# A change to a kernel

A Trainium2 kernel in Tile for eight cores. Each change is traced through the code before it is run; then its result is given, and at the end why.

## The reference

~~~python
import math
import jax, jax.numpy as jnp
from jax import lax
import numpy as np
D_MODEL = 1024
BATCH = 1
SEQ = 512
DEPTH = 1
N_META = 16
ATTN_HEADS = 4
ATTN_HEAD_DIM = 64
ATTN_VALUE_DIM = 2 * ATTN_HEAD_DIM
ATTN_WIDTH = ATTN_HEADS * ATTN_VALUE_DIM
CONV_WIDTH = D_MODEL - ATTN_WIDTH
CONV_K = 3
MIX_WIDTH = ATTN_WIDTH + CONV_WIDTH
IN_PROJ_WIDTH = 3 * ATTN_WIDTH + 3 * CONV_WIDTH
N_EXPERTS = 16
EC_CAPACITY_FACTOR = 2
D_FF_EXPERT = 2 * D_MODEL
ROPE_THETA = 10000.0
Q_BLOCK = 128
NORM_EPS = 1e-6
kernel_name = "hymba_diffattn_shortconv_ec_moe"
def rms_norm(x, g):
    xf = x.astype(jnp.float32)
    y = xf * lax.rsqrt(jnp.mean(xf * xf, axis=-1, keepdims=True) + NORM_EPS)
    return (y * g.astype(jnp.float32)).astype(x.dtype)
def rope_tables(n):
    d = ATTN_HEAD_DIM
    inv_freq = ROPE_THETA ** (-jnp.arange(0, d, 2, dtype=jnp.float32) / d)
    ang = jnp.arange(n, dtype=jnp.float32)[:, None] * inv_freq[None, :]
    ang = jnp.concatenate([ang, ang], axis=-1)
    return jnp.cos(ang), jnp.sin(ang)
def apply_rope(x, cos, sin):
    half = x.shape[-1] // 2
    x1, x2 = x[..., :half], x[..., half:]
    rot = jnp.concatenate([-x2, x1], axis=-1)
    return (x * cos + rot * sin).astype(x.dtype)
def diff_attention_group(q, k, v, lq1, lk1, lq2, lk2, subln_g, lam_init, cos, sin):
    B, L, _ = q.shape
    Lp = cos.shape[0]
    H, d = ATTN_HEADS, ATTN_HEAD_DIM
    pad = Lp - L
    q = jnp.pad(q.reshape(B, L, H, 2, d), ((0, 0), (0, pad), (0, 0), (0, 0), (0, 0)))
    k = jnp.pad(k.reshape(B, L, H, 2, d), ((0, 0), (0, pad), (0, 0), (0, 0), (0, 0)))
    v = jnp.pad(v.reshape(B, L, H, 2 * d), ((0, 0), (0, pad), (0, 0), (0, 0)))
    q = apply_rope(q.transpose(0, 2, 3, 1, 4), cos, sin)
    k = apply_rope(k.transpose(0, 2, 3, 1, 4), cos, sin)
    v32 = v.transpose(0, 2, 1, 3).astype(jnp.float32)
    lam = (jnp.exp(jnp.sum(lq1.astype(jnp.float32) * lk1.astype(jnp.float32)))
           - jnp.exp(jnp.sum(lq2.astype(jnp.float32) * lk2.astype(jnp.float32)))
           + lam_init)
    key_valid = jnp.arange(Lp) < L
    scale = d ** -0.5
    n_blk = Lp // Q_BLOCK
    qb = jnp.moveaxis(q.reshape(B, H, 2, n_blk, Q_BLOCK, d), 3, 0)
    def one_block(qi):
        s = jnp.einsum('bhiqd,bhikd->bhiqk', qi, k,
                       preferred_element_type=jnp.float32) * scale
        s = jnp.where(key_valid, s, jnp.finfo(jnp.float32).min)
        p = jax.nn.softmax(s, axis=-1)
        a = p[:, :, 0] - lam * p[:, :, 1]
        return jnp.einsum('bhqk,bhkv->bhqv', a, v32)
    o = lax.map(one_block, qb)
    o = o.transpose(1, 0, 3, 2, 4).reshape(B, Lp, H, 2 * d)[:, :L]
    o = rms_norm(o, subln_g) * (1.0 - lam_init)
    return o.reshape(B, L, ATTN_WIDTH).astype(q.dtype)
def centred_depthwise_conv(u, w):
    L = u.shape[1]
    half = CONV_K // 2
    up = jnp.pad(u, ((0, 0), (half, half), (0, 0)))
    return sum(w[j] * up[:, j:j + L] for j in range(CONV_K))
def expert_choice_ffn(h, w_router, w_gate, w_up, w_down):
    B, L, D = h.shape
    cap = EC_CAPACITY_FACTOR * L // N_EXPERTS
    def one_group(hs):
        logits = jnp.einsum('ld,de->le', hs, w_router, preferred_element_type=jnp.float32)
        aff = jax.nn.softmax(logits, axis=-1)
        g, idx = lax.top_k(aff.T, cap)
        xg = hs[idx]
        a = jnp.einsum('ecd,edf->ecf', xg, w_gate)
        u = jnp.einsum('ecd,edf->ecf', xg, w_up)
        y = jnp.einsum('ecf,efd->ecd', jax.nn.silu(a) * u, w_down)
        y = y * g[..., None].astype(y.dtype)
        out = jnp.zeros((L, D), y.dtype).at[idx.reshape(-1)].add(y.reshape(-1, D))
        return out.astype(hs.dtype)
    return lax.map(one_group, h)
def setup_float32(seed: int = 0) -> dict:
    key = jax.random.key(0)
    ks = jax.random.split(key, 20)
    f32 = jnp.float32
    nrm = lambda k, shape, s: jax.random.normal(k, shape, f32) * s
    gain = lambda k, shape: 1.0 + 0.02 * jax.random.normal(k, shape, f32)
    return {
        "x": nrm(ks[0], (BATCH, SEQ, D_MODEL), 1.0),
        "meta_tokens": nrm(ks[1], (N_META, D_MODEL), 1.0),
        "mix_norm_g": gain(ks[2], (DEPTH, D_MODEL)),
        "w_in": nrm(ks[3], (DEPTH, D_MODEL, IN_PROJ_WIDTH), D_MODEL ** -0.5),
        "conv_w": nrm(ks[4], (DEPTH, CONV_K, CONV_WIDTH), CONV_K ** -0.5),
        "lambda_q1": nrm(ks[5], (DEPTH, ATTN_HEAD_DIM), 0.1),
        "lambda_k1": nrm(ks[6], (DEPTH, ATTN_HEAD_DIM), 0.1),
        "lambda_q2": nrm(ks[7], (DEPTH, ATTN_HEAD_DIM), 0.1),
        "lambda_k2": nrm(ks[8], (DEPTH, ATTN_HEAD_DIM), 0.1),
        "attn_subln_g": gain(ks[9], (DEPTH, ATTN_VALUE_DIM)),
        "w_out": nrm(ks[10], (DEPTH, MIX_WIDTH, D_MODEL), MIX_WIDTH ** -0.5),
        "ffn_norm_g": gain(ks[11], (DEPTH, D_MODEL)),
        "w_router": nrm(ks[12], (DEPTH, D_MODEL, N_EXPERTS), D_MODEL ** -0.5),
        "w_gate": nrm(ks[13], (DEPTH, N_EXPERTS, D_MODEL, D_FF_EXPERT), D_MODEL ** -0.5),
        "w_up": nrm(ks[14], (DEPTH, N_EXPERTS, D_MODEL, D_FF_EXPERT), D_MODEL ** -0.5),
        "w_down": nrm(ks[15], (DEPTH, N_EXPERTS, D_FF_EXPERT, D_MODEL), D_FF_EXPERT ** -0.5),
        "final_norm_g": gain(ks[16], (D_MODEL,)),
    }
def reference_float32(x, meta_tokens, mix_norm_g, w_in, conv_w, lambda_q1, lambda_k1, lambda_q2,
              lambda_k2, attn_subln_g, w_out, ffn_norm_g, w_router, w_gate, w_up, w_down,
              final_norm_g):
    B = x.shape[0]
    meta = jnp.broadcast_to(meta_tokens.astype(x.dtype)[None], (B, N_META, D_MODEL))
    h = jnp.concatenate([meta, x], axis=1)
    L = h.shape[1]
    Lp = -(-L // Q_BLOCK) * Q_BLOCK
    cos, sin = rope_tables(Lp)
    splits = [ATTN_WIDTH, 2 * ATTN_WIDTH, 3 * ATTN_WIDTH,
              3 * ATTN_WIDTH + CONV_WIDTH, 3 * ATTN_WIDTH + 2 * CONV_WIDTH]
    for l in range(DEPTH):
        lam_init = 0.8 - 0.6 * math.exp(-0.3 * l)
        hn = rms_norm(h, mix_norm_g[l])
        proj = jnp.einsum('bld,dp->blp', hn, w_in[l])
        q, k, v, cx, cb, cc = jnp.split(proj, splits, axis=-1)
        attn = diff_attention_group(q, k, v, lambda_q1[l], lambda_k1[l], lambda_q2[l],
                                    lambda_k2[l], attn_subln_g[l], lam_init, cos, sin)
        conv = cb * centred_depthwise_conv(cc * cx, conv_w[l])
        mixed = jnp.concatenate([attn, conv.astype(attn.dtype)], axis=-1)
        h = h + jnp.einsum('blm,md->bld', mixed, w_out[l])
        h = h + expert_choice_ffn(rms_norm(h, ffn_norm_g[l]), w_router[l], w_gate[l],
                                  w_up[l], w_down[l])
    y = rms_norm(h, final_norm_g)
    return y[:, N_META:, :]
_drawn_inputs = setup_float32
def setup_float32(seed=0):
    import zlib
    import numpy as np
    out = dict(_drawn_inputs(seed))
    spreads = {}
    factors = {'lambda_q1': 8.0,
     'lambda_k2': 2.9,
     'attn_subln_g': 5.13,
     'ffn_norm_g': 4.893,
     'final_norm_g': 2.848}
    for name, (base, spread) in spreads.items():
        noise = np.random.default_rng([zlib.crc32(name.encode()), seed]).standard_normal(out[name].shape)
        drawn = base * np.exp(spread * noise) if base else spread * noise
        out[name] = __import__('jax').numpy.asarray(drawn.astype(out[name].dtype))
    for name, factor in factors.items():
        out[name] = (out[name] * factor).astype(out[name].dtype)
    return out
def setup_inputs():
    return {k: jnp.asarray(v).astype(jnp.bfloat16) for k, v in setup_float32(0).items()}
def reference(**inputs):
    out = reference_float32(**{k: v.astype(jnp.float32) for k, v in inputs.items()})
    return jax.tree.map(lambda v: v.astype(jnp.bfloat16), out)
~~~

## The kernel

This version passes the check below. Parts that the changes do not touch are left out, as marked.

~~~python
import contextlib
import ml_dtypes
import numpy as np
import concourse.bass as bass
from concourse import mybir
from concourse.libnrt import PhysicalAddress, get_dma_mask_from_physical, logical_to_physical_core_id
BF = mybir.dt.bfloat16
F16 = mybir.dt.float16
F32 = mybir.dt.float32
ALU = mybir.AluOpType
ACT = mybir.ActivationFunctionType
AX = mybir.AxisListType
GROUPS = [list(range(8))]
L = 528
CAP = 66
OWN = 64
OT = 80
D = 1024
KT = 8
TILES = [(16, 128), (144, 128), (272, 128), (400, 128), (0, 16)]
HALVES = [(0, 272), (272, 256)]
TINY = 1.5e-38
RING = 14
def input_shard_spec():
    ax = ("core_a", "core_b", "hbm")
    return {
        "w_gate": (None, ax, None, None),
        "w_up": (None, ax, None, None),
        "w_down": (None, ax, None, None),
    }
def _tables():
    j = np.arange(32, dtype=np.float32)
    inv = np.float32(10000.0) ** (-(2.0 * j) / np.float32(64.0))
    ang = np.arange(L, dtype=np.float32)[None, :] * inv.astype(np.float32)[:, None]
    cos = np.cos(ang).astype(np.float32)
    sin = np.sin(ang).astype(np.float32)
    esel = np.zeros((8, 32, 2, 128), dtype=np.float32)
    for c in range(8):
        for q in range(2):
            for z in range(2):
                esel[c, 16 * z + 2 * c + q, q, :] = 1.0
    return np.stack([cos, sin], axis=1), esel
def kernel(tc, ins, outs):
    nc = tc.nc
    V, S, G, T, SP = nc.vector, nc.scalar, nc.gpsimd, nc.tensor, nc.sync
# ... lines 46 to 53 left out
    def sync_dep(a, b):
        tc.add_manual_dep(
            a.ins, b.ins.name,
            mybir.DependencyInfo(mybir.DependencyClass.Sync, mybir.DependencyReason.DATA),
            reason="pace",
        )
    with contextlib.ExitStack() as es:
# ... lines 61 to 69 left out
        def big(name, dt=F32, shape=(128, 2, 512)):
            return ps2.tile(list(shape), dt, name=name, tag="big")
        def acc(name, dt=F32, shape=(128, 2, 512)):
            return psa.tile(list(shape), dt, name=name, tag="acc")
        def small(name, shape, dt=F32):
            return ps1.tile(list(shape), dt, name=name, tag="small")
        class Slab:
            def __init__(self, pool, nbytes, name, tag):
                self.ap = pool.tile([128, nbytes // 4], F32, name=name, tag=tag)[:]
                self.pos = 0
            def take(self, shape, dt=F32):
                size = 4 if dt == F32 else 2
                n = int(np.prod(shape[1:])) * size
                w = self.ap[0:shape[0], self.pos // 4:(self.pos + n + 3) // 4]
                self.pos += (n + 3) // 4 * 4
                assert self.pos <= self.ap.shape[1] * 4, (self.pos, self.ap.shape)
                w = w if dt == F32 else w.bitcast(dt)
                w = w[:, 0:n // size]
                if len(shape) == 2:
                    return w
                lab = "abcd"[:len(shape) - 1]
                kw = {ch: v for ch, v in zip(lab, shape[1:])}
                return w.rearrange("p (" + " ".join(lab) + ") -> p " + " ".join(lab), **kw)
        def rtile(name, shape, dt=F32):
            return Slab(rq, 2112, name, "rq").take(shape, dt)
        def fslab(name):
            return Slab(ring, 8192, name, "ring")
# ... lines 97 to 102 left out
        ET = mybir.EngineType
        ms.enter_context(tc.manual_schedule(engines={ET.PE, ET.Activation, ET.DVE, ET.Pool, ET.SP}))
        xown = sp.tile([128, KT, OT], BF, name="xown")
        xt = T3.take([128, 5, D], BF)
# ... lines 107 to 111 left out
        ident = cp.tile([128, 128], BF, name="ident")
        gmix = cp.tile([8, 128], BF, name="gmix")
        grow = cp.tile([32, 128], BF, name="grow")
        lamv = cp.tile([1, 4, 64], BF, name="lamv")
        eselT = cp.tile([32, 2, 128], F16, name="eselT")
        gfr = cp.tile([1, D], BF, name="gfr")
        onesr = cp.tile([1, OWN], BF, name="onesr")
        epsT = cp.tile([128, 512], BF, name="epsT")
        iotaT = cp.tile([128, CAP], BF, name="iotaT")
        warm = cp.tile([1, 8], F32, name="warm")
        ss = sp.tile([128, 5], F32, name="ss")
        dm = cp.tile([128, 512], BF, name="dm")
# ... lines 124 to 129 left out
        S.dma_start(out=gmix[:], in_=ins["mix_norm_g"].rearrange("o (k p) -> (o k) p", p=128))
        S.dma_start(out=xt[0:16, 4, :], in_=meta[:, :])
        S.activation(warm[:], warm[:], ACT.Exp)
        for i in range(4):
            SP.dma_start(out=xt[:, i, :], in_=x[128 * i:128 * i + 128, :])
        SP.dma_start(out=csT[0:32], in_=cs_d[:, :, :])
        wo_a = T3.take([128, 4, D], BF)
        wo_c = T2.take([128, 8, D], BF)
        wo = ins["w_out"][0]
        pid = nc.sync.partition_id()
        gid = nc.gpsimd.partition_id()
        def wcol(dst, off, n, mul):
            SP.dma_start(out=dst, in_=w_in[:, bass.ds(mul + off, n)].rearrange("(k p) f -> p k f", p=128))
        wcol(wqk[:, :, 0, :], 0, 64, pid * 64)
        wcol(wqk[:, :, 1, :], 512, 64, pid * 64)
        wcol(wv, 1024, 128, (pid // 2) * 128)
        for b in (2, 0, 1):
            wcol(wx[:, :, b, :], 1536 + 512 * b, 64, pid * 64)
        prev = [SP.dma_start(out=wo_a, in_=wo[0:512, :].rearrange("(h p) d -> p h d", p=128))]
        SP.dma_start(out=grow[17:20, 0:64], in_=ins["conv_w"][0][:, bass.ds(pid * 64, 64)])
        SP.dma_start(out=grow[8:16, :], in_=ins["ffn_norm_g"].rearrange("o (k p) -> (o k) p", p=128))
        SP.dma_start(out=grow[16:17, :], in_=ins["attn_subln_g"][:, :])
        prev.append(SP.dma_start(out=wo_c[0:64], in_=wo[512:1024, :].rearrange("(r p) d -> p r d", p=64)))
        gu = {}
        wdt = {}
        def paced(dst, src):
            d = SP.dma_start(out=dst, in_=src)
            depth = 4 if len(prev) < 2 + 4 * RING else 8
            if len(prev) > depth:
                sync_dep(d, prev[-depth])
            prev.append(d)
# ... lines 161 to 181 left out
        def stream():
            for j in range(24):
                yield from load(j)
            while True:
                yield
# ... lines 187 to 189 left out
        def load_to(n):
            while loaded[0] < min(int(4 * n), 96):
                next(pieces)
                loaded[0] += 1
        wr16 = rtile("wr16", [16, 64, 16], BF)
        smalls = [
            (wr16, ins["w_router"][0].rearrange("(a p) e -> a p e", p=64)),
            *((lamv[:, i, :], ins[n][:, :]) for i, n in enumerate(("lambda_q1", "lambda_q2", "lambda_k1", "lambda_k2"))),
            (eselT[:], esel_d[bass.ds(pid, 1), :, :, :].rearrange("o p a b -> (o p) a b")),
            (gfr[:], ins["final_norm_g"][None, :]),
        ]
        for i, (dst, src) in enumerate(smalls):
            load_to((i + 2) / 2)
            SP.dma_start(out=dst, in_=src)
        load_to(RING - 7)
        def zero_bank(ap, m, n):
            T.matmul(ap, zz[:, 0:m], zz[:, 0:n], start=True, stop=False)
        zz = cp.tile([1, 512], BF, name="zz")
        neghalf = cp.tile([128, 8], F32, name="neghalf")
        onesf = cp.tile([128, 128], F32, name="onesf")
        onesb = cp.tile([128, 1], BF, name="onesb")
        Kc = cp.tile([128, 4], F32, name="Kc")
        identf = cp.tile([128, 128], F32, name="identf")
        identh = cp.tile([128, 128], F16, name="identh")
# ... lines 214 to 219 left out
        epsb = cp.tile([128, 1], F32, name="epsb")
# ... lines 221 to 247 left out
        def dummy(t, n, w=512):
            for _ in range(n):
                T.matmul(t[:, 0, 0:w], dm[:, 0:128], dm[:, 0:w], start=True, stop=True)
# ... lines 251 to 254 left out
        rstd = sp.tile([128, 5], F32, name="rstd")
        gm = cp.tile([128, KT], F32, name="gm")
        g1 = cp.tile([128, KT], F32, name="g1")
        g2 = cp.tile([128, KT], F32, name="g2")
# ... lines 259 to 264 left out
        def row_rstd(c):
            G.tensor_scalar(rstd[:, c], ss[:, c], 1.0 / D, 1e-6, op0=ALU.mult, op1=ALU.add)
            G.tensor_tensor(rstd[:, c], rstd[:, c], neghalf[:, c], op=ALU.pow)
        def table_rows(t):
            for n in (32, 64):
                G.tensor_copy(t[n:2 * n], t[0:n])
        gps = big("gps", BF, (128, 8))
        for i in (0, 1, 2, 4, 3):
# ... lines 273 to 284 left out
            dummy(dacc, (0, 1, 1, 4, 1)[i])
        row_rstd(slice(0, 3))
        table_rows(cosT)
        row_rstd(slice(3, 5))
        table_rows(sinT)
        def compare_tables():
            G.iota(iotaT[:], [[1, CAP]], base=0, channel_multiplier=0, allow_small_or_imprecise_dtypes=True)
            G.memset(epsT[:], TINY)
            G.affine_select(epsT[:, 0:128], epsT[:, 0:128], [[1, 128]], ALU.is_gt, 0.0, base=0, channel_multiplier=-1)
            for i in (1, 2, 3):
                e3 = epsT[:, 128 * i:128 * i + 128].rearrange("p (a b) -> p a b", b=16)
                G.affine_select(e3, e3, [[16, 8], [0, 16]], ALU.is_ge, 0.0, base=15, channel_multiplier=-1)
        def qk_split(k):
            src = wqk[:, k].rearrange("p t (h j) -> p t h j", h=2)
            V.tensor_scalar(wqh[:, k].rearrange("p (h t j) -> p t h j", h=2, t=2), src, g1[:, k:k + 1], None, op0=ALU.mult)
            S.activation(wql[:, k].rearrange("p (h t j) -> p t h j", h=2, t=2), src, ACT.Copy, scale=g2[:, k:k + 1])
# ... lines 301 to 303 left out
        def proj1(dst, hb, w, first, last):
            h0, hn_ = HALVES[hb]
            for k in range(KT):
                T.matmul(dst(hb), w[:, k, :], xT[:, k, h0:h0 + hn_], start=(first and k == 0), stop=(last and k == KT - 1))
# ... lines 308 to 323 left out
        cosR, sinR = cosT, sinT
        for hb, (h0, hn_) in enumerate(HALVES):
            hs = slice(h0, h0 + hn_)
            S.copy(Rb[:, hs], Rps[:, hb, 0:hn_])
            G.tensor_tensor(sinR[:, hs], Rb[:, hs], sinT[:, hs], op=ALU.mult)
# ... lines 329 to 331 left out
        for k in range(KT):
            S.activation(wcc[:, k, 64:128], wx[:, k, 2, :], ACT.Copy, scale=g2[:, k:k + 1])
        for hb, (h0, hn_) in enumerate(HALVES):
            hs = slice(h0, h0 + hn_)
            t1, t2 = rt[hb], rt2[hb]
            V.tensor_tensor(t1[:, 0:hn_], qkp[:, hb, 0:hn_], cosR[:, hs], op=ALU.mult)
# ... lines 338 to 349 left out
        mx = sp.tile([128, 5], BF, name="mx")
        def vproj(i):
            t0, n = TILES[i]
            m = 0
            for w in (wvh, wvl):
                for k in range(KT):
                    T.matmul(vps[:n, vsl[i], :], xT[:, k, t0:t0 + n], w[:, k, :], start=(m == 0), stop=(m == 15))
                    m += 1
        def maxpass(i):
            t0, n = TILES[i]
            sps = big("sps")
            for hv in range(2):
                T.matmul(sps[:n, hv, 0:264], qhi[:, t0:t0 + n], ksh[:, 264 * hv:264 * hv + 264], start=True, stop=True)
            V.reduce_max(mx[:n, i:i + 1], sps[:n, :, 0:264], axis=AX.XY)
# ... lines 364 to 367 left out
        vproj(4)
        for i, (t0, n) in enumerate(TILES):
            S.activation(vh[:n, i, 0:128], vps[:n, vsl[i], :], ACT.Copy, scale=rstd[:n, i:i + 1])
        for k in range(KT):
# ... lines 372 to 376 left out
        proj1(ccd, 1, wcc, True, True)
        for i, (t0, n) in enumerate(TILES):
            V.scalar_tensor_tensor(vl[:n, i, :], vps[:n, vsl[i], :], rstd[:n, i:i + 1], vh[:n, i, 0:128], op0=ALU.mult, op1=ALU.subtract)
        maxpass(3)
# ... lines 381 to 383 left out
        proj1(xbd, 0, wch, True, False)
        for hb, (h0, hn_) in enumerate(HALVES):
            hs = slice(h0, h0 + hn_)
            V.tensor_tensor(qlo[:, hs], rt[hb][:, 0:hn_], qhi[:, hs], op=ALU.subtract)
            for b in (0, 64):
# ... lines 389 to 391 left out
        mrow = big("mrow")
        for i, (t0, n) in enumerate(TILES):
            hb, c0 = (0, t0) if t0 < 272 else (1, t0 - 272)
            T.matmul(mrow[0:1, hb, c0:c0 + n], mx[:n, i:i + 1], ident[:n, :n], start=True, stop=True)
        for hb, (h0, hn_) in enumerate(HALVES):
            V.tensor_scalar(qhi[32:33, h0:h0 + hn_], mrow[0:1, hb, 0:hn_], -1.0 / 256, None, op0=ALU.mult)
        proj1(xbd, 1, wch, True, False)
        for hb, (h0, hn_) in enumerate(HALVES):
            hs = slice(h0, h0 + hn_)
            S.copy(cv[:, hs], ccps[hb][64:128, 0:hn_])
        G.tensor_copy(xown[:, :, 0:64], xT[:, :, bass.ds(gid * 64 + 16, 64)])
# ... lines 403 to 405 left out
        def oac(i):
            return oA[:, i, :] if i < 3 else oB[:] if i == 3 else o4
        def scores(i):
            t0, n = TILES[i]
            sps = big("sps")
            for hv in range(2):
                cs = slice(264 * hv, 264 * hv + 264)
                T.matmul(sps[:n, hv, 0:264], ksh[:, t0:t0 + n], qlo[:, cs], start=True, stop=False)
                T.matmul(sps[:n, hv, 0:264], ksh[:, t0:t0 + n], qhi[:, cs], start=False, stop=False)
                T.matmul(sps[:n, hv, 0:264], klsh[:, t0:t0 + n], qhi[:, cs], start=False, stop=True)
            pfs[i] = rtile("pf", [128, L])
            two = lambda t: t.rearrange("p (a b) -> p a b", a=2)
            S.activation(two(ph[:n, i, :]), sps[:n, :, 0:264], ACT.Exp, scale=0.125)
            S.activation(two(pfs[i])[:n], sps[:n, :, 0:264], ACT.Exp, scale=0.125)
        pfs = {}
        def pl_sub(i):
            n = TILES[i][1]
            V.tensor_tensor(pl[:n, i, :], pfs[i][:n, :], ph[:n, i, :], op=ALU.subtract)
        def pv_part(i, qi, last=False):
            t0, n = TILES[i]
            q0, qn = TILES[qi]
            o = oac(qi)
            qs = slice(q0, q0 + qn)
            if not last:
                T.matmul(o[:qn], ph[:n, i, qs], vh[:n, i, :], start=False, stop=False)
                T.matmul(o[:qn, 0:128], ph[:n, i, qs], vl[:n, i, :], start=False, stop=False)
            else:
                T.matmul(o[:qn], pl[:n, i, qs], vh[:n, i, :], start=False, stop=(i == 4 and qi in (2, 3, 4)))
        def pv(i):
            for grp in ((0, 1, 2), (3,)) if i == 4 else ((0, 1, 2, 3),):
                for last in (False, True):
                    for qi in grp:
                        pv_part(i, qi, last)
        def cc_evac(hb):
            h0, hn_ = HALVES[hb]
            hs = slice(h0, h0 + hn_)
            V.tensor_tensor(ccs[:, hs], ccps[hb][0:64, 0:hn_], cv[:, hs], op=ALU.add)
            G.tensor_tensor(ccs[:, hs], ccs[:, hs], R2[:, hs], op=ALU.mult)
        def u_evac(hb):
            h0, hn_ = HALVES[hb]
            hs = slice(h0, h0 + hn_)
            V.tensor_tensor(up[:, 1 + h0:1 + h0 + hn_], xbp[0:64, hb, 0:hn_], ccs[:, hs], op=ALU.mult)
        cc_evac(0)
# ... lines 449 to 453 left out
        gcol = cp.tile([128, 32], F32, name="gcol")
# ... lines 455 to 471 left out
        wrg = cp.tile([128, KT, 16], F32, name="wrg")
        lprod = cp.tile([1, 2, 64], F32, name="lprod")
# ... lines 474 to 476 left out
        lsum = cp.tile([1, 2], F32, name="lsum")
        V.reduce_sum(lsum[:], lprod[:], axis=AX.X)
        lexp = cp.tile([1, 2], F32, name="lexp")
        S.activation(lexp[:], lsum[:], ACT.Exp)
        nlam1 = cp.tile([1, 1], F32, name="nlam1")
        nlam = cp.tile([OT, 1], F32, name="nlam")
        pl_sub(2)
        scores(3)
        for hb, (h0, hn_) in enumerate(HALVES):
            hs = slice(h0, h0 + hn_)
            V.tensor_tensor(ccs[:, hs], xbp[64:128, hb, 0:hn_], cv[:, hs], op=ALU.mult)
        cvx = ccs[:, 16:L].rearrange("p (a b) -> p a b", a=8)
# ... lines 489 to 508 left out
        rc = sp.tile([128, 5], F32, name="rc")
        om = Slab(rq, 2112, "om", "rq").take([OT, 128])
        with tc.collective(replica_groups=GROUPS, shared_outs=[crx, orx], sems=3) as cc:
            i1 = cc.remote_dma_broadcast_einops(crx, chl, remote_sem=cc.sems[0], rearrange="R p S f -> S p R f")
            cc.wait_inc(cc.sems[0], i1, acquire=[crx])
            osv = osb[0:64].rearrange("p (i h) v -> p i h v", h=2)
            V.reciprocal(rc[0:16, 4:5], o4[0:16, 128:129])
            S.activation(om[64:80], o4[0:16, 0:128], ACT.Copy, scale=rc[0:16, 4:5])
            V.reciprocal(rc[:, 0:3], oA[:, :, 128])
            def o_evac(h):
                hs = slice(64 * h, 64 * h + 64)
                V.tensor_tensor(osv[:, 0:3, h, :], oA[hs, :, 0:128], rc[hs, 0:3].unsqueeze(2).to_broadcast([64, 3, 128]), op=ALU.mult)
            o_evac(0)
            V.reciprocal(rc[:, 3:4], oB[:, 128:129])
            o_evac(1)
            for h in range(2):
                hs = slice(64 * h, 64 * h + 64)
                S.activation(osv[:, 3, h, :], oB[hs, 0:128], ACT.Copy, scale=rc[hs, 3:4])
            i3 = cc.remote_dma_broadcast_einops(orx[64:80], om[64:80], remote_sem=cc.sems[2], repeat="R p f -> S p R f")
            i2 = cc.remote_dma_broadcast_einops(orx[0:64], osb[0:64], remote_sem=cc.sems[1], rearrange="R p S f -> S p R f")
            cc.wait_inc(cc.sems[2], i3, acquire=[orx[64:80]])
            cc.wait_inc(cc.sems[1], i2, acquire=[orx[0:64]])
        S.activation(warm[:], warm[:], ACT.Sqrt)
        load_to(RING)
# ... lines 533 to 536 left out
        for dc in range(KT):
            ds = slice(128 * dc, 128 * dc + 128)
            for r in range(8):
                T.matmul(hpv(dc), wo_c[:, r, ds], crx[:, r, :], start=False, stop=False)
# ... lines 541 to 547 left out
        def router_rows(es):
            for e in es:
                for h in range(2):
                    T.matmul(wrp[64 * h:64 * h + 64, e, :], wr16[:, :, e], ident[0:16, h:16:2], start=True, stop=True)
# ... lines 552 to 556 left out
        oss = sp.tile([OT, 4], F32, name="oss")
# ... lines 558 to 578 left out
        for a in (0, 2):
# ... lines 580 to 582 left out
            for dc in range(KT):
                ds = slice(128 * dc, 128 * dc + 128)
                for w in (oh, ol):
                    for h in (a, a + 1):
                        T.matmul(hpv(dc), wo_a[:, h, ds], w[:, h, :], start=False, stop=(w is ol and h == 3 and dc in (3, 7)))
        afl = sp.tile([32, L], F16, name="afl")
        afx = afl[:, 16:L].rearrange("q (g r p) -> q g r p", g=4, r=8)
        e2 = contextlib.ExitStack()
        cc = e2.enter_context(tc.collective(replica_groups=GROUPS, shared_outs=[afx, hnF], sems=2))
        V.tensor_tensor(wrg[:].rearrange("p k e -> p e k"), wrp, gcol[:, 8:16].unsqueeze(1).to_broadcast([128, 16, KT]), op=ALU.mult)
        h2T = sp.tile([128, KT, OT], F32, name="h2T")
# ... lines 594 to 601 left out
        h2s = sp.tile([128, 2, OT], F32, name="h2s")
        lmx = sp.tile([OT, 1], F32, name="lmx")
        lgm = sp.tile([OT, 16], F32, name="lgm")
# ... lines 605 to 617 left out
        hr = sp.tile([OT, 1], F32, name="hr")
# ... lines 619 to 621 left out
        aex = sp.tile([OT, 16], F32, name="aex")
        asum = sp.tile([OT, 1], F32, name="asum")
        S.activation(aex[:], lgm[:], ACT.Exp, scale=hr[:], accum_out=asum[:])
        arc = sp.tile([OT, 1], F32, name="arc")
        V.reciprocal(arc[:], asum[:])
        arcs = sp.tile([OT, 1], F32, name="arcs")
        a2 = sp.tile([OT, 2, 16], F16, name="a2")
# ... lines 629 to 633 left out
        afT = sp.tile([32, OWN], F16, name="afT")
        V.tensor_copy(afT[:], afp[:, 0:OWN])
        V.tensor_copy(afl[:, 0:16], afp[:, OWN:OT])
        gf = sp.tile([OWN, D], BF, name="gf")
# ... lines 638 to 643 left out
        for b in range(2):
            S.activation(hn[:, 512 * b:512 * b + 512], htp[:OWN, b, :], ACT.Copy, scale=hr[:OWN])
        h2N = sp.tile([OWN, D], F32, name="h2N")
        S.copy(h2N[:], htp[:OWN].rearrange("p a b -> p (a b)"))
        S.activation(warm[:], warm[:], ACT.Silu)
        xg = []
        def gather(e, gps_):
            for dc in range(KT):
                for g in range(4):
                    T.matmul(
                        gps_[dc // 4][:, CAP * (dc % 4):CAP * (dc % 4) + CAP], hnF[:, g, 128 * dc:128 * dc + 128],
                        oneh[:, e, g, :], start=(g == 0), stop=(g == 3),
                    )
        def gather_evac(e, gps_):
            xge = sp.tile([128, KT, CAP], BF, name=f"xg{e}")
            for b in range(2):
                V.tensor_tensor(
                    xge[:, 4 * b:4 * b + 4, :], gps_[b].rearrange("p (a f) -> p a f", a=4),
                    gcol[:, 8 + 4 * b:12 + 4 * b].unsqueeze(2).to_broadcast([128, 4, CAP]), op=ALU.mult,
                )
            xg.append(xge)
        hTs = []
        one = small
        def gate_up(e, fb):
            gp = one("gup", [128, 4, CAP])
            for q, nm in enumerate(("w_gate", "w_up")):
                for c in range(2):
                    for k in range(KT):
                        T.matmul(gp[:, 2 * q + c, :], gu[nm, e, fb][:, k, 128 * c:128 * c + 128], xg[e][:, k, :], start=(k == 0), stop=(k == KT - 1))
            sg = rp.tile([128, 2, CAP], F32, name="sg")
            S.activation(sg[:], gp[:, 0:2, :], ACT.Silu)
            V.tensor_tensor(hTs[e][:, 2 * fb:2 * fb + 2, :], gp[:, 2:4, :], sg[:], op=ALU.mult)
        DM = (4, 2, 2, 1, 0, 2, 2)
        with e2:
            i1 = cc.remote_dma_broadcast_einops(afx, afT[:], remote_sem=cc.sems[0], repeat="R q (g p) -> S q g R p", sizes={"g": 4})
            i2 = cc.remote_dma_broadcast_einops(hnF, hn, remote_sem=cc.sems[1], repeat="R (g p) f -> S (R p) g f", sizes={"g": 4})
            cc.wait_inc(cc.sems[0], i1, acquire=[afx])
            cc.wait_inc(cc.sems[1], i2, acquire=[hnF])
            rkt = acc("rkt")
            dacc2 = rkt[:, 1:2, :]
            dummy(dacc2, DM[0])
            cps = small("cps", [128, 40])
            cpa = cps[:, 0:8].rearrange("p (i j) -> p i j", j=2)
            for i in range(4):
                T.matmul(cpa[:, i, :], afl[:, 16 + 128 * i:144 + 128 * i], eselT[:, :, 0], start=True, stop=True)
            for j in range(2):
                T.matmul(cps[:, 8 + 16 * j:24 + 16 * j], eselT[:, j, :], afl[:, 0:16], start=True, stop=True)
            rpss = [big("rps0", F32, (128, 512)), small("rps1", [128, 512])]
            for j in range(2):
                T.matmul(rpss[j][:], eselT[:, j, :], afl[:, 16:L], start=True, stop=True)
            acm = sp.tile([128, 40], F32, name="acm")
            V.tensor_copy(acm[:], cps[:])
            acol = acm[:, 0:8].rearrange("p (i j) -> p i j", j=2)
            mcm = rtile("mcm", [128, 2, 4, 17])
            for j in range(2):
                G.tensor_copy(mcm[:, j, :, 16], Kc[:])
            kcm = sp.tile([128, 2, 4], F32, name="kcm")
            for j in range(2):
                for i in range(4):
                    G.tensor_scalar(mcm[:, j, i, 0:16], acm[:, 8 + 16 * j:24 + 16 * j], acol[:, i, j:j + 1], None, op0=ALU.is_ge)
            cmp_ = Slab(sp, 10560, "T4b", "T4").take([128, 2, 4, 512], BF)
            rs = sp.tile([128, 2, 4], F32, name="rs")
            rsh = sp.tile([128, 2, 4], F16, name="rsh")
            rkb = sp.tile([128, 2, 4], BF, name="rkb")
            def rank_cmp(j, i):
                w = 512 - 128 * i
                V.scalar_tensor_tensor(
                    cmp_[:, j, i, 0:w], rpss[j][:, 128 * i:512], acol[:, i, j:j + 1], epsT[:, 0:w],
                    op0=ALU.subtract, op1=ALU.is_lt, accum_out=rs[:, j, i:i + 1],
                )
            def rank_add(j, i):
                for g in range(i + 1, 4):
                    c0 = 128 * (g - i)
                    T.matmul(rkps[j][:, g:g + 1], cmp_[:, j, i, c0:c0 + 128], onesb[:], start=False, stop=False)
            def rank_sum(j):
                T.matmul(rkps[j], identh[:], rsh[:, j, :], start=False, stop=True)
                V.tensor_copy(rkb[:, j, :], rkps[j])
                V.tensor_tensor(
                    oneh[:, j], iotaT[:, 0:CAP].unsqueeze(1).to_broadcast([128, 4, CAP]),
                    rkb[:, j, :].unsqueeze(2).to_broadcast([128, 4, CAP]), op=ALU.is_equal,
                )
            rkps = [rkt[:, 0, 4 * j:4 * j + 4] for j in range(2)]
            zero_bank(rkps[0], 128, 4)
            xg0p = [big(f"xg0p{b}", F32, (128, 4 * CAP))[:] for b in range(2)]
            dummy(dacc2, DM[1])
            for i in range(4):
                rank_cmp(0, i)
                rank_add(0, i)
                if i < 3:
                    dummy(dacc2, DM[2 + i])
            V.reduce_sum(kcm[:, 0], mcm[:, 0], axis=AX.X)
            V.tensor_tensor(rsh[:, 0, :], kcm[:, 0], rs[:, 0, :], op=ALU.subtract)
            rank_sum(0)
            dummy(dacc2, DM[5])
            gather(0, xg0p)
            for i in range(3):
                rank_cmp(1, i)
            dummy(dacc2, DM[6])
            gather_evac(0, xg0p)
            rank_cmp(1, 3)
            V.reduce_sum(kcm[:, 1], mcm[:, 1], axis=AX.X)
            V.tensor_tensor(rsh[:, 1, :], kcm[:, 1], rs[:, 1, :], op=ALU.subtract)
            hTs.append(rtile("hT0", [128, 16, CAP], BF))
            gate_up(0, 0)
            gate_up(0, 1)
            zero_bank(rkps[1], 128, 4)
            for i in range(3):
                rank_add(1, i)
            rank_sum(1)
        acs.close()
        psm = es.enter_context(tc.psum_pool(name="psm", bufs=2))
        psn = es.enter_context(tc.psum_pool(name="psn", bufs=1))
        def bank(tag, shape, dt=F32, name=None):
            return psn.tile(list(shape), dt, name=name or tag, tag=tag)
        def one(name, shape, dt=F32):
            return psm.tile(list(shape), dt, name=name, tag="one")
        T4 = Slab(sp, 10560, "T4c", "T4")
        sT = T4.take([128, 2, 4, 128], F16)
        yS = [T4.take([128, D], BF) for _ in range(2)]
        jk = T4.take([OWN, 512], BF)
        jk2 = T4.take([OWN, 256], BF)
        rslab = Slab(ring, 8192, "rv", "ring")
        cslab = Slab(ring, 8192, "cs", "ring")
        sc = cslab.take([128, 2, 4, CAP], F16)
        E = cslab.take([128, 4, OWN], BF)
        T3 = Slab(sp, 18432, "T3h", "T3")
        hA = T3.take([OWN, 768])
        hG = T3.take([OWN, 512])
        cq = sp.tile([OWN, 4], F32, name="cq")
        c3 = sp.tile([OWN, 1], F32, name="c3")
        V.memset(cq[:, 3:4], 1e-6)
        cols = sp.tile([OWN, 1], F32, name="cols")
        fr = sp.tile([OWN, 1], F32, name="fr")
        for j in range(2):
            G.tensor_tensor(sc[:, j], oneh[:, j], acol[:, :, j].unsqueeze(2).to_broadcast([128, 4, CAP]), op=ALU.mult)
        G.memset(E, 0.0)
        eye = sp.tile([128, 16], F32, name="eye")
        V.reduce_sum(eye[:], ident[:].rearrange("q (r p) -> q p r", p=16), axis=AX.X)
        for g in range(4):
            G.tensor_copy(E[:, g, 16 * g:16 * g + 16], eye[:])
        yTs = {}
        G.memset(sT[64:128], 0.0)
        for t in yS:
            G.memset(t[64:128, :], 0.0)
        def down(e, q, mid=None):
            yT = yTs[e, q] = rp.tile([128, 2, CAP], BF, name="yT")
            ytp = one("ytp", [128, 2, CAP])
            for dc in range(2):
                if dc == 1 and mid:
                    mid()
                for fc in range(16):
                    T.matmul(ytp[:, dc, :], wdt[e, q][:, fc, 128 * dc:128 * dc + 128], hTs[e][:, fc, :], start=(fc == 0), stop=(fc == 15))
            V.tensor_copy(yT[:], ytp[:])
        def rows(e, q):
            ytr = bank("ytr", (CAP, 256), BF)
            for dc in range(2):
                T.transpose(ytr[:, 128 * dc:128 * dc + 128], yTs[e, q][:, dc, :], ident[:])
            V.tensor_copy(yS[e][0:CAP, 256 * q:256 * q + 256], ytr[:])
        rv = {}
        ct = {}
        def scatter(q, gs=range(4)):
            if gs[0] == 0:
                ct[q] = [bank(t, (128, 2, 256)) for t in ("ctA", "ctB")]
            for g in gs:
                for e in range(2):
                    T.matmul(ct[q][g // 2][:, g % 2, :], sT[:, e, g, :], yS[e][:, 256 * q:256 * q + 256], start=(e == 0), stop=(e == 1))
        def scatter3(e, gs):
            for g in gs:
                T.matmul(ct[3][g][:], sT[:, e, g, :], yS[e][:, 768:1024], start=(e == 0), stop=(e == 1))
        def evac_a(q):
            V.tensor_scalar(csb[q % 2][:, 0:2, :], ct[q][0][:], 1.0 / 1024, None, op0=ALU.mult)
        def send(q):
            cs = csb[q % 2]
            def put(g0, g1, sem):
                i1 = cc.remote_dma_broadcast_einops(rv[q][:, g0:g1], cs[:, g0:g1], remote_sem=cc.sems[sem], rearrange="R (S p) g f -> S (R p) g f")
                cc.wait_inc(cc.sems[sem], i1, acquire=[rv[q][:, g0:g1]])
            if q < 3:
                S.activation(cs[:, 2:4, :], ct[q][1][:], ACT.Copy, scale=1.0 / 1024)
                put(0, 4, q)
            else:
                for g in (0, 2):
                    V.tensor_scalar(cs[:, g, :], ct[q][g][:], 1.0 / 1024, None, op0=ALU.mult)
                    S.activation(cs[:, g + 1, :], ct[q][g + 1][:], ACT.Copy, scale=1.0 / 1024)
                    put(g, g + 2, 3 + g // 2)
        cm = {}
        def reduce(q):
            for g in range(4):
                T.matmul(cm[q], E[:, g, :], rv[q][:, g, :], start=(g == 0 and q < 3), stop=(g == 3))
        def free(n):
            load_to(RING + 6 + max(0, n - 2))
        xg1p = [bank(f"ct{b}", (128, 4 * CAP)) for b in "AB"]
        for fb in range(2, 4):
            gate_up(0, fb)
        gather(1, [t[:] for t in xg1p])
        gather_evac(1, [t[:] for t in xg1p])
        for q in range(4):
            rv[q] = rslab.take([128, 4, 256], BF)
        csb = [cslab.take([128, 4, 256], BF) for _ in range(2)]
        fall = Slab(sp, 16384, "T2c", "T2").take([OWN, 8, D], BF)
        G.memset(fall, 0.0)
        with tc.collective(replica_groups=GROUPS, shared_outs=[*rv.values(), fall], sems=13) as cc:
            for fb in range(4, 8):
                gate_up(0, fb)
                free(fb + 1)
            for q in range(4):
                down(0, q, (lambda: rows(0, q - 1)) if q else None)
                free(9 + q)
            hTs.append(rtile("hT1", [128, 16, CAP], BF))
            for fb in range(8):
                gate_up(1, fb)
                free(13 + fb)
                if fb == 0:
                    rows(0, 3)
            stp = [bank(f"ct{b}", (CAP, 4, 128), F16) for b in "AB"]
            for j in range(2):
                for g in range(4):
                    T.transpose(stp[j][:, g, :], sc[:, j, g, :], identh[:])
                (V.tensor_copy, S.copy)[j](sT[0:CAP, j], stp[j][:])
            S.activation(warm[:], warm[:], ACT.Sqrt)
            down(1, 0)
            down(1, 1, lambda: rows(1, 0))
            scatter(0)
            evac_a(0)
            send(0)
            rows(1, 1)
            scatter(1)
            evac_a(1)
            send(1)
            down(1, 2)
            yl = [one("yl0", [128, CAP]), bank("cm01", (128, CAP), F32, "yl1")]
            def last(c):
                for dc in range(2):
                    for fc in range(4 * c, 4 * c + 4):
                        T.matmul(yl[dc][:], wdt[1, 3][:, fc, 128 * dc:128 * dc + 128], hTs[1][:, fc, :], start=(fc == 0), stop=(fc == 15))
            last(0)
            last(1)
            rows(1, 2)
            last(2)
            scatter(2, (0, 1))
            evac_a(2)
            last(3)
            yT = yTs[1, 3] = rp.tile([128, 2, CAP], BF, name="yT")
            for dc in range(2):
                S.copy(yT[:, dc, :], yl[dc][:])
            scatter(2, (2, 3))
            rows(1, 3)
            send(2)
            ct[3] = [bank("ctC", (128, 256)), bank("cm2", (128, 256)), one("ct3a", [128, 256]), one("ct3b", [128, 256])]
            scatter3(0, range(4))
            scatter3(1, range(4))
            send(3)
            for q, t in enumerate(("cm01", "ctB", "ctA", "ytr")):
                cm[q] = bank(t, (OWN, 256), F32, f"cmq{q}")[:]
            cm3 = cm[3]
            zero_bank(cm3, OWN, 256)
            S.copy(cm3, h2N[:, 768:1024])
            for q in range(3):
                qs = slice(256 * q, 256 * q + 256)
                reduce(q)
                V.tensor_tensor(hA[:, qs], cm[q], h2N[:, qs], op=ALU.add)
                if q < 2:
                    S.activation(jk[:, 0:256], hA[:, qs], ACT.Square, scale=1.0 / 32, accum_out=cq[:, q:q + 1])
                    G.tensor_tensor(hG[:, qs], hA[:, qs], gf[:, qs], op=ALU.mult)
                else:
                    V.scalar_tensor_tensor(jk2, hA[:, qs], 1.0 / 1024, hA[:, qs], op0=ALU.mult, op1=ALU.mult, accum_out=cq[:, 2:3])
            V.reduce_sum(cols[:], cq[:], axis=AX.X)
            reduce(3)
            S.activation(jk[:, 256:512], cm3, ACT.Square, scale=1.0 / 32, accum_out=c3[:])
            S.activation(fr[:], c3[:], ACT.Sqrt, bias=cols[:, 0:1])
            V.reciprocal(fr[:], fr[:])
            fo = rtile("fo", [OWN, D], BF)
            o2 = out[0].rearrange("(r p) d -> p r d", p=OWN)
            S.activation(fo[:, 0:512], hG[:, 0:512], ACT.Copy, scale=fr[:, 0:1])
            V.scalar_tensor_tensor(fo[:, 768:1024], cm3, fr[:, 0:1], gf[:, 768:1024], op0=ALU.mult, op1=ALU.mult)
            V.scalar_tensor_tensor(fo[:, 512:768], hA[:, 512:768], fr[:, 0:1], gf[:, 512:768], op0=ALU.mult, op1=ALU.mult)
            parts = [(slice(r, r+1), slice(0, D)) for r in range(8)]
            for arm in tc.SwitchCoreId([ET.Pool], n=256):
                rank = arm.logical % 8
                first = arm.logical - rank
                dst = logical_to_physical_core_id(first, arm.node_id_4, trn_type="TRN2")
                pa = PhysicalAddress.from_phys(dst)
                legal = get_dma_mask_from_physical(arm.pa.phys, dst)
                senders = [logical_to_physical_core_id(first + r, arm.node_id_4, trn_type="TRN2") for r in range(8)]
                incs = [get_dma_mask_from_physical(p, dst).bit_count() for p in senders]
                for q in (3, 2, 0, 1):
                    qs = slice(256 * q, 256 * q + 256)
                    part = rank
                    cc.remote_dma(
                        fall[:, rank, qs], fo[:, qs], remote_sem=cc.sems[5 + part], pid=pa.pnc, routing_id=pa.rid,
                        dma_engine_mask=legal,
                    )
                if rank == 0:
                    for part, (rs, cs) in enumerate(parts):
                        n = 4 * sum(incs[rs])
                        cc.wait_inc(cc.sems[5 + part], n, acquire=[fall[:, rs, cs]])
        ms.close()
        SP.dma_start(out=o2[:, 0, :], in_=fo[:])
        for eng, (rs, cs) in zip((S, S, S, S, SP, SP, SP, SP), parts):
            eng.dma_start(out=o2[:, rs, cs], in_=fall[:, rs, cs])
~~~

## The check

Each version is built for the chip and then run in the instruction-level simulator with its race detector on. The run must end, and the outputs must be finite and agree with the reference within bounds. A version can fail by a data race, a semaphore race, a deadlock, NaN or inf, wrong values, a read of memory that it has not written, or a refusal by the build. The simulator fills memory that was never written with NaN and refuses most reads of bytes that still belong to an earlier tile. Tile gives a tile its slot at its first write; tiles of one tag take their slots in the order in which the code first writes them, while other ready work may be reordered; a deadlock over slots is found when the kernel is built. The race detector takes semaphore waits and drains, with what follows from them, as order. Queue order serves between TensorE's matmuls and transposes, except in the row-tile case below; on another engine it does not order a compute instruction's write after an earlier compute instruction's read, whatever the distance. It also counts as data races, when nothing orders them, two engines on one PSUM bank and 32-partition quadrant, reads included; two matmuls from different row tiles of one tiling mode into one bank and quadrant; and two Pool instructions in which different Q7 cores both read or both write the same 16 partitions, the cores being counted from each operand's start partition. A wait on an engine's compute instruction covers its earlier compute instructions. Most reads of SBUF or PSUM bytes last written under another tensor's name are refused, padding included.

## Change 1, to the kernel above

~~~diff
--- before.py
+++ after.py
@@ -841,7 +841,7 @@
         csb = [cslab.take([128, 4, 256], BF) for _ in range(2)]
         fall = Slab(sp, 16384, "T2c", "T2").take([OWN, 8, D], BF)
         G.memset(fall, 0.0)
-        with tc.collective(replica_groups=GROUPS, shared_outs=[*rv.values(), fall], sems=13) as cc:
+        with tc.collective(replica_groups=GROUPS, shared_outs=[*rv.values(), fall], sems=9) as cc:
             for fb in range(4, 8):
                 gate_up(0, fb)
                 free(fb + 1)
@@ -916,7 +916,8 @@
             S.activation(fo[:, 0:512], hG[:, 0:512], ACT.Copy, scale=fr[:, 0:1])
             V.scalar_tensor_tensor(fo[:, 768:1024], cm3, fr[:, 0:1], gf[:, 768:1024], op0=ALU.mult, op1=ALU.mult)
             V.scalar_tensor_tensor(fo[:, 512:768], hA[:, 512:768], fr[:, 0:1], gf[:, 512:768], op0=ALU.mult, op1=ALU.mult)
-            parts = [(slice(r, r+1), slice(0, D)) for r in range(8)]
+            parts = (slice(0, 2), slice(2, 5, 2), slice(5, 7), slice(3, 8, 4))
+            part_of = {r: i for i, rs in enumerate(parts) for r in range(8)[rs]}
             for arm in tc.SwitchCoreId([ET.Pool], n=256):
                 rank = arm.logical % 8
                 first = arm.logical - rank
@@ -927,16 +928,14 @@
                 incs = [get_dma_mask_from_physical(p, dst).bit_count() for p in senders]
                 for q in (3, 2, 0, 1):
                     qs = slice(256 * q, 256 * q + 256)
-                    part = rank
                     cc.remote_dma(
-                        fall[:, rank, qs], fo[:, qs], remote_sem=cc.sems[5 + part], pid=pa.pnc, routing_id=pa.rid,
+                        fall[:, rank, qs], fo[:, qs], remote_sem=cc.sems[5 + part_of[rank]], pid=pa.pnc, routing_id=pa.rid,
                         dma_engine_mask=legal,
                     )
                 if rank == 0:
-                    for part, (rs, cs) in enumerate(parts):
-                        n = 4 * sum(incs[rs])
-                        cc.wait_inc(cc.sems[5 + part], n, acquire=[fall[:, rs, cs]])
+                    for i, rs in enumerate(parts):
+                        cc.wait_inc(cc.sems[5 + i], 4 * sum(incs[rs]), acquire=[fall[:, rs, :]])
         ms.close()
         SP.dma_start(out=o2[:, 0, :], in_=fo[:])
-        for eng, (rs, cs) in zip((S, S, S, S, SP, SP, SP, SP), parts):
-            eng.dma_start(out=o2[:, rs, cs], in_=fall[:, rs, cs])
+        for eng, rs in zip((S, SP, S, SP), (slice(1, 2), *parts[1:])):
+            eng.dma_start(out=o2[:, rs, :], in_=fall[:, rs, :])
~~~

### Trace

1. The hunks, in order.
 - Hunk 1: `sems=13` becomes `sems=9` on the last collective, so the legal indices are `cc.sems[0]` to `cc.sems[8]`.
 - Hunk 2: `parts` turns from eight `(row slice, column slice)` pairs into four row slices, two of them with a step. A dictionary `part_of` is new.
 - Hunk 3: the `remote_sem` of the final `cc.remote_dma` becomes `cc.sems[5 + part_of[rank]]`. On rank 0 four `wait_inc` calls replace eight, with `acquire=[fall[:, rs, :]]`.
 - Hunk 3, tail: four output DMAs from `fall` replace eight. Row block 0 of `out` is now written only by `SP.dma_start(out=o2[:, 0, :], in_=fo[:])`. No tile, tag, slot or PSUM bank changes.

2. Semaphore indices. `send(q)` for q = 0, 1, 2 calls `put(0, 4, q)`, which uses sems 0, 1, 2. For q = 3 the loop `for g in (0, 2)` calls `put(g, g + 2, 3 + g // 2)`, which uses sems 3 and 4. The final gather uses `5 + part_of[rank]` with values 0 to 3, so sems 5 to 8. The highest index is 8 and nine semaphores exist. No final index equals one used by `send`, so neither user can feed the other's wait.

3. The partition of ranks. `range(8)[slice(0, 2)]` is 0, 1. `range(8)[slice(2, 5, 2)]` is 2, 4. `range(8)[slice(5, 7)]` is 5, 6. `range(8)[slice(3, 8, 4)]` is 3, 7. The union is 0 to 7 with no repeat, so `part_of` = {0:0, 1:0, 2:1, 4:1, 5:2, 6:2, 3:3, 7:3}. Every rank finds a key and no KeyError is possible.

4. Counts. `incs` is a list with one entry per sender, `get_dma_mask_from_physical(p, dst).bit_count()`. A sender issues four DMAs, `for q in (3, 2, 0, 1)`, each with `dma_engine_mask=legal`, where `legal` is built from that arm's own physical core and `dst`. A sender r therefore adds 4 * incs[r].
 - First part: `incs[0:2]` gives 4 * (incs[0] + incs[1]), and exactly ranks 0 and 1 raise sem 5.
 - Middle part: `incs[2:5:2]` is [incs[2], incs[4]], and ranks 2 and 4 raise sem 6.
 - Last part: `incs[3:8:4]` is [incs[3], incs[7]], and ranks 3 and 7 raise sem 8.
 Each wait equals the sum of all increments to its semaphore, even where two senders have different masks. With at most 16 engines per sender the largest count is 4 * 32 = 128, against 64 before. No wait is short and none can starve.

5. Can different increments meet one of these waits? Two senders now share a semaphore, and the Trainium skill's DMA page warns that two DMAs in flight on one semaphore can satisfy a partial wait before the first has landed. The danger is an intermediate threshold. Here each semaphore has one wait, and its threshold is the whole total: with any single increment from either sender missing, the value stays below it. All eight DMAs of the pair must have finished. The same form already runs with many senders per semaphore in `put`, where one wait takes the contributions of all eight cores to a broadcast. The earlier wait values on sems 0 to 4 are separate. That suspicion closes at `4 * sum(incs[rs])`.

6. Who waits and who receives? Only rank 0 of the group is the destination, through `dst` from `first`. Other ranks receive nothing on sems 5 to 8 and execute no wait on them. The `if rank == 0` guard and the arm structure are unaltered, so no other core is left with an unsatisfied wait. All ranks, rank 0 included, issue their sends in the arm before any wait, so rank 0's wait on sem 5 for its own contribution does not block its own sends.

7. Bytes acquired and read. The waits acquire rows {0, 1}, {2, 4}, {5, 6}, {3, 7}, each of width D. The four column blocks of 256 cover 0 to 1023, so an acquired row is a fully written row. Reads after `ms.close()`: `zip((S, SP, S, SP), (slice(1, 2), *parts[1:]))` gives S row 1, SP rows 2 and 4, S rows 5 and 6, SP rows 3 and 7. Row 1 lies inside the acquire of {0, 1}. Each other read is identical to its acquire. Is any read row left without a wait? None: 1, 2, 4, 5, 6, 3, 7 are all covered.

8. Interleaved footprints. Rows 2, 4 span the bytes of row 3 in `fall`, and rows 3, 7 span 4, 5, 6. If dependency tracking used a bounding range, would an order break? The reads are ordered after acquires, and a wider range would only add edges: the four waits all sit on the Pool in list order, and the reads come after all of them in code. No cycle arises, since no wait depends on an output DMA. With exact footprints the sets are disjoint. The remote writes of row 3 end at the sem 8 wait; the read of rows 2, 4 does not touch their bytes.

9. Legality of stepped slices. `fall` is `[OWN, 8, D]` taken from a slab of 16384 bytes per partition, which is 8 * 1024 * 2 exactly. `fall[:, 2:5:2, :]` is [64, 2, 1024] with a middle step of 2048 elements; `fall[:, 3:8:4, :]` has step 4096 and ends at row 7, inside the tensor. Partitions come from dim 0, and the later steps stay within the partition's own 16384 bytes, as the Trainium skill's DMA rules require. The last dim is contiguous. Stepped slices are already used in `ident[0:16, h:16:2]`. On the DRAM side `o2[:, rs, :]` is [64, 2, 1024] with the same counts. The pattern is 128 runs of 2 KiB, far below any descriptor limit.

10. Row block 0 of `out`. Formerly an SP DMA from `fo` was followed by an S DMA from `fall[:, 0:1]` to the same DRAM rows. Now only the `fo` one remains. On rank 0 the sent `fall[:, 0, :]` is a copy of `fo`, so the values agree. `fo` is written in full before that DMA: columns 0:512 by ScalarE, 512:768 and 768:1024 by VectorE. A write-after-write pair vanishes with the removed DMA.

11. Ranks other than 0. Rows 1 to 7 of their output stay at the zeros of `G.memset(fall, 0.0)`, as before; row block 0 is now their own `fo` where it was zeros. Neither content is the full result, so comparing every core's output would reject the earlier version too. A harness that summed the cores' outputs would notice, but nothing printed points to summing, and the destination is always logical core `first`. No NaN is read, since `fall` is memset on every core and `fo` is finite.

12. Names. `for i, rs in enumerate(parts)` rebinds `rs`, also the name of the rank-sum tile captured by `rank_cmp`. That closure made its last call before this point, and `e2` has ended. `cs` is no longer bound there, and its later uses are gone too.

13. Weighing. The riskiest new access is the strided read of `fall[:, 3:8:4, :]`, filled by two senders on one semaphore. It is closed by the wait for the full `4 * sum(incs[rs])` with the same slice acquired. Residual risk lies in how outputs of non-zero ranks are treated and in footprint precision for interleaved rows. The forecast is that the version passes.

Verdict before the run: it passes the check (chance of passing: 88 in 100).

### Result

The version passed the check.

## Why change 1 passed

A near version gave wrong values:

~~~text
AssertionError: relative error 4.999846e-01 > 2e-2
assert 0.49998458067585133 < 0.02
~~~

From that version to this one:

~~~diff
--- before.py
+++ after.py
@@ -842,5 +842,5 @@
         fall = Slab(sp, 16384, "T2c", "T2").take([OWN, 8, D], BF)
         G.memset(fall, 0.0)
-        with tc.collective(replica_groups=GROUPS, shared_outs=[*rv.values(), fall], sems=13) as cc:
+        with tc.collective(replica_groups=GROUPS, shared_outs=[*rv.values(), fall], sems=9) as cc:
             for fb in range(4, 8):
                 gate_up(0, fb)
@@ -917,5 +917,6 @@
             V.scalar_tensor_tensor(fo[:, 768:1024], cm3, fr[:, 0:1], gf[:, 768:1024], op0=ALU.mult, op1=ALU.mult)
             V.scalar_tensor_tensor(fo[:, 512:768], hA[:, 512:768], fr[:, 0:1], gf[:, 512:768], op0=ALU.mult, op1=ALU.mult)
-            parts = [(slice(r, r+1), slice(0, D)) for r in range(8)]
+            parts = (slice(0, 2), slice(2, 5, 2), slice(5, 7), slice(3, 8, 4))
+            part_of = {r: i for i, rs in enumerate(parts) for r in range(8)[rs]}
             for arm in tc.SwitchCoreId([ET.Pool], n=256):
                 rank = arm.logical % 8
@@ -928,15 +929,13 @@
                 for q in (3, 2, 0, 1):
                     qs = slice(256 * q, 256 * q + 256)
-                    part = rank
                     cc.remote_dma(
-                        fall[:, rank, qs], fo[:, qs], remote_sem=cc.sems[5 + part], pid=pa.pnc, routing_id=pa.rid,
+                        fall[:, rank, qs], fo[:, qs], remote_sem=cc.sems[5 + part_of[rank]], pid=pa.pnc, routing_id=pa.rid,
                         dma_engine_mask=legal,
                     )
                 if rank == 0:
-                    for part, (rs, cs) in enumerate(parts):
-                        n = 4 * sum(incs[rs])
-                        cc.wait_inc(cc.sems[5 + part], n, acquire=[fall[:, rs, cs]])
+                    for i, rs in enumerate(parts):
+                        cc.wait_inc(cc.sems[5 + i], 4 * sum(incs[rs]), acquire=[fall[:, rs, :]])
         ms.close()
         SP.dma_start(out=o2[:, 0, :], in_=fo[:])
-        for eng, (rs, cs) in zip((S,S,SP,SP,S,S,SP,SP), [parts[i] for i in (2,1,6,4,0,1,2,3)]):
-            eng.dma_start(out=o2[:, rs, cs], in_=fall[:, rs, cs])
+        for eng, rs in zip((S, SP, S, SP), (slice(1, 2), *parts[1:])):
+            eng.dma_start(out=o2[:, rs, :], in_=fall[:, rs, :])
~~~

The easiest place to break is the list of rows copied out at the end, because only `o2` decides the result.

`SP.dma_start(out=o2[:, 0, :], in_=fo[:])` writes block 0. `zip((S, SP, S, SP), (slice(1, 2), *parts[1:]))` writes 1, then 2 and 4, then 5 and 6, then 3 and 7. All eight blocks are written once.

The near version's list `(2,1,6,4,0,1,2,3)` names blocks 1 and 2 twice and never 5 or 7. With two of eight equal blocks missing, an error norm near sqrt(2/8) = 0.5 is expected; the message gives 0.49998. The code and message agree on that cause.

The regrouped counts hold too. Each sender issues four DMAs on the semaphore of `part_of[rank]`, and the declaration asks for `4 * sum(incs[rs])` over exactly those senders. That is the whole total, so no partial threshold exists. Waiting for the full count is the Trainium skill's rule for DMA completion. Each row read lies in an acquired slice. The run passed; a chip run is not run.

The trace in hindsight. The forecast was right. Step 7 decided it, by listing the rows read as 1, 2, 4, 5, 6, 3, 7, with block 0 supplied by `fo` in step 10; steps 3 to 5 closed the counts.

Step 6 is false in "execute no wait on them": the output reads stand after the join, so on every rank they wait for the largest count over the arms, and the join pads the other arms up to it.

Step 8 is false in "the four waits all sit on the Pool in list order": `cc.wait_inc` here, without `block_collective=True`, executes nothing itself, and later accesses of the acquired rows wait.

The pass settles the doubts of step 13 about other ranks' outputs and interleaved rows, for the simulator only.

To carry over. When a change regroups the copies from a gather buffer to the output, list every block each copy writes and check that all are present, besides checking that each completion count equals the sum over the senders now sharing its semaphore.
